# A change to a kernel

A Trainium2 kernel in Tile for eight cores. Each change is traced through the code before it is run; then its result is given, and at the end why.

## The inputs

From the reference program:

~~~python
D_MODEL = 1024
BATCH = 1
SEQ = 512
DEPTH = 1
GDN_HEADS = 8
GDN_HEAD_DIM = 128
GDN_WIDTH = GDN_HEADS * GDN_HEAD_DIM
CONV_WIDTH = 4
GDN_CHUNK = 64
FOX_HEADS = 16
FOX_HEAD_DIM = 64
FOX_WIDTH = FOX_HEADS * FOX_HEAD_DIM
FOX_BLOCK = 128
D_FF = -(-8 * D_MODEL // (3 * 256)) * 256
EPS = 1e-6
IN_SPLITS = (
    GDN_WIDTH, GDN_WIDTH, GDN_WIDTH,
    GDN_WIDTH,
    GDN_HEADS, GDN_HEADS,
    FOX_WIDTH, FOX_WIDTH, FOX_WIDTH,
    FOX_HEADS,
    FOX_WIDTH,
    D_MODEL, D_MODEL,
)
D_IN = sum(IN_SPLITS)
kernel_name = "hybrid_gdn_fox_gated_merge"
_drawn_inputs = setup_float32
def setup_float32(seed: int = 0) -> dict:
    key = jax.random.key(0)
    ks = jax.random.split(key, 20)
    f32 = jnp.float32
    def dense(k, fan_in, fan_out):
        return jax.random.normal(k, (DEPTH, fan_in, fan_out), f32) * fan_in ** -0.5
    def gain(k, n):
        return 1.0 + 0.02 * jax.random.normal(k, (DEPTH, n), f32)
    x = jax.random.normal(ks[0], (BATCH, SEQ, D_MODEL), f32)
    dt = jnp.exp(jax.random.uniform(ks[5], (DEPTH, GDN_HEADS), f32,
                                    minval=np.log(1e-3), maxval=np.log(1e-1)))
    return {
        "x": x,
        "norm_mix_w": gain(ks[1], D_MODEL),
        "w_in": dense(ks[2], D_MODEL, D_IN),
        "conv_w": jax.random.normal(ks[3], (DEPTH, CONV_WIDTH, 3 * GDN_WIDTH), f32) * CONV_WIDTH ** -0.5,
        "a_log": jnp.log(jax.random.uniform(ks[4], (DEPTH, GDN_HEADS), f32, minval=1.0, maxval=16.0)),
        "dt_bias": dt + jnp.log(-jnp.expm1(-dt)),
        "gdn_norm_w": gain(ks[6], GDN_HEAD_DIM),
        "fox_f_bias": jax.random.uniform(ks[7], (DEPTH, FOX_HEADS), f32, minval=1.0, maxval=4.0),
        "w_branch_a": dense(ks[8], GDN_WIDTH, D_MODEL),
        "w_branch_b": dense(ks[9], FOX_WIDTH, D_MODEL),
        "w_out": dense(ks[10], D_MODEL, D_MODEL),
        "norm_ffn_w": gain(ks[11], D_MODEL),
        "w_gate": dense(ks[12], D_MODEL, D_FF),
        "w_up": dense(ks[13], D_MODEL, D_FF),
        "w_down": dense(ks[14], D_FF, D_MODEL),
        "norm_final_w": 1.0 + 0.02 * jax.random.normal(ks[15], (D_MODEL,), f32),
    }
def setup_float32(seed=0):
    import zlib
    import numpy as np
    out = dict(_drawn_inputs(seed))
    spreads = {}
    factors = {'norm_mix_w': 4.354, 'gdn_norm_w': 8.0, 'norm_ffn_w': 13.378, 'norm_final_w': 8.189}
    for name, (base, spread) in spreads.items():
        noise = np.random.default_rng([zlib.crc32(name.encode()), seed]).standard_normal(out[name].shape)
        drawn = base * np.exp(spread * noise) if base else spread * noise
        out[name] = __import__('jax').numpy.asarray(drawn.astype(out[name].dtype))
    for name, factor in factors.items():
        out[name] = (out[name] * factor).astype(out[name].dtype)
    return out
def setup_inputs():
    return {k: jnp.asarray(v).astype(jnp.bfloat16) for k, v in setup_float32(0).items()}
~~~

## The kernel

This version passes the check below.

~~~python
import numpy as np
import ml_dtypes
from concourse import mybir, bass
AF = mybir.ActivationFunctionType
OP = mybir.AluOpType
BF = mybir.dt.bfloat16
F32 = mybir.dt.float32
AX = ("core_a", "core_b", "hbm")
GRP = [list(range(8))]
def input_shard_spec():
    return {
        "w_gate": (None, None, AX),
        "w_up": (None, None, AX),
        "w_down": (None, AX, None),
        "a_log": (None, AX),
        "dt_bias": (None, AX),
        "fox_f_bias": (None, AX),
    }
def _consts():
    i = np.arange(128)
    ident = np.eye(128)
    triu = (i[:, None] <= i[None, :]).astype(np.float32)
    sl = (i[:, None] > i[None, :]).astype(np.float32)
    cm = np.where(i[None, :] > i[:, None], -1e30, 0.0)
    masks = []
    for b in (1, 2, 4, 8, 16, 32, 64):
        j, c = i[:, None], i[None, :]
        m = (j // (2 * b) == c // (2 * b)) & ((c // b) % 2 == 1) & ((j // b) % 2 == 0)
        masks.append(m.astype(np.float32))
    big = np.stack([triu, sl, cm] + masks, 1).reshape(128, -1)
    return ident.astype(ml_dtypes.bfloat16), big.astype(ml_dtypes.bfloat16)
def kernel(tc, ins, outs):
    nc = tc.nc
    x = ins["x"][0]
    out = outs[0][0]
    w = ins["w_in"][0]
    V, A, PE, G = nc.vector, nc.scalar, nc.tensor, nc.gpsimd
    c_id, c_big = _consts()
    t_id = nc.inline_tensor(c_id, name="c_id")
    t_big = nc.inline_tensor(c_big, name="c_big")
    pid = nc.sync.partition_id()
    def mm(o, l, r, start, stop, tr=False):
        return PE.matmul(o, l, r, start=start, stop=stop, skip_group_check=True, is_transpose=tr or None)
    def act(o, i, f, **k):
        return A.activation(o, i, f, **k)
    def table(name):
        A.preload_act_table_set(name)
    NLE, EXP = "natural_log_exp_and_others", "exp_and_others"
    ET = mybir.EngineType
    with tc.sbuf_pool(name="sb", bufs=1) as sb, tc.psum_pool(name="ps", bufs=1) as ps, \
            tc.manual_schedule(engines={ET.PE, ET.Activation, nc.vector.engine, nc.sync.engine}):
        def T(shape, dt, name, tag=None, bufs=None):
            tag = tag or SHARE.get(name)
            if tag is None:
                return sb.tile(shape, dt, name=name)
            return sb.tile(shape, dt, name=name, tag=tag, bufs=bufs or 1)
        SHARE = {}
        for tag, names in (
                ("xt0", "lnx0"), ("xt1", "rb0"), ("xt2", "rb1"),
                ("w_k", "dn00"), ("w_v", "dn01"), ("w_q", "dn10"), ("w_z", "dn11"),
                ("w_fq", "rd00"), ("w_fk", "rd01"), ("w_fv", "rd10"), ("w_fo", "rd11"),
                ("cb0", "junk1"), ("cb1", "junk3"), ("kq", "junk0"), ("uw", "junk2"),
                ("L3", "fw10"), ("L4", "fw11"), ("L5", "rso0"), ("L6", "rso1"), ("xt3", "gu00 gu02 gu11"), ("th_k", "thz"), ("th_v", "tho"), ("egb", "sq_q"),
                ("L0", "gu01"), ("L1", "gu10"), ("L2", "gu12"),
                ("PT", "fall"), ("xn0", "HT0"), ("xn1", "HT1")):
            for n in [tag] + names.split():
                SHARE[n] = tag
        _n = [0]
        def P(tag, shape, dt=F32):
            _n[0] += 1
            return ps.tile(shape, dt, name=f"{tag}{_n[0]}", tag=tag, bufs={"tu": 3, "y": 2, "x": 3}[tag])
        zero = T([128, 512], BF, "zero")
        V.memset(zero[:], 0.0)
        eps = T([128, 2], F32, "eps")
        V.memset(eps[:, 0:1], 1e-6)
        V.memset(eps[:, 1:2], 5.12e-10)
        ones = T([128, 128], BF, "ones")
        V.memset(ones[:], 1.0)
        ones1k = T([128, 128], BF, "ones1k")
        V.memset(ones1k[:], 1.0 / 1024)
        ones128 = T([128, 128], BF, "ones128")
        V.memset(ones128[:], 1.0 / 128)
        half4 = T([128, 4], F32, "half4")
        V.memset(half4[:], -0.5)
        sgn = T([128, 4, 4], F32, "sgn")
        V.memset(sgn[:], -1.0)
        V.memset(sgn[:, :, 0:1], 1.0)
        coef = T([128, 4], F32, "coef")
        V.memset(coef[:], -1.0)
        cwr = T([128, 128], BF, "cwr")
        nfr = T([128, 128], BF, "nfr")
        nrow = T([128, 128], BF, "nrow")
        bias4 = T([128, 4], BF, "bias4")
        V.memset(bias4[:], 0.0)
        warm = P("tu", [128, 512])
        def keep_warm(n):
            for _ in range(n):
                mm(warm[:], zero[:, 0:128], zero[:], True, True)
        table(NLE)
        xt = [T([128, 1024], BF, f"xt{i}") for i in range(4)]
        ident = T([128, 128], BF, "ident")
        big = T([128, 10, 128], BF, "big")
        alog = T([128, 1], BF, "alog")
        w4 = T([128, 8, 4], BF, "w4")
        apid = nc.scalar.partition_id()
        nc.scalar.dma_start(out=nrow[0:8, :], in_=ins["norm_mix_w"][0].rearrange("(k p) -> k p", p=128))
        for c in (1, 2, 0):
            nc.scalar.dma_start(out=cwr[4 * c:4 * c + 4, :], in_=ins["conv_w"][0][:, bass.ds(apid * 128 + 1024 * c, 128)])
        nc.gpsimd.dma_start(out=bias4[:, 0:1], in_=ins["dt_bias"][0:1, 0:1].partition_broadcast(128))
        nc.gpsimd.dma_start(out=bias4[:, 2:4], in_=ins["fox_f_bias"][0:1, 0:2].partition_broadcast(128))
        nc.gpsimd.dma_start(out=alog[:], in_=ins["a_log"][0:1, 0:1].partition_broadcast(128))
        nc.gpsimd.dma_start(out=nfr[0:8, :], in_=ins["norm_ffn_w"][0].rearrange("(k p) -> k p", p=128))
        nc.gpsimd.dma_start(out=nfr[8:16, :], in_=ins["norm_final_w"].rearrange("(k p) -> k p", p=128))
        nc.gpsimd.dma_start(out=nfr[16:17, :], in_=ins["gdn_norm_w"][0:1, :])
        for i in range(2):
            nc.sync.dma_start(out=xt[i][:], in_=x[i * 128:(i + 1) * 128, :])
        nc.sync.dma_start(out=ident[:], in_=t_id[:, :])
        for i in range(2, 4):
            nc.sync.dma_start(out=xt[i][:], in_=x[i * 128:(i + 1) * 128, :])
        ws = {}
        def load_w(name, off):
            t = T([128, 8, 128], BF, "w_" + name)
            nc.sync.dma_start(out=t[:], in_=w[:, bass.ds(pid * 128 + off, 128)].rearrange("(k p) c -> p k c", p=128))
            ws[name] = t
        load_w("k", 1024)
        nc.sync.dma_start(out=w4[:, :, 0:1], in_=w[:, bass.ds(pid + 4096, 1)].rearrange("(k p) c -> p k c", p=128))
        nc.sync.dma_start(out=w4[:, :, 1:2], in_=w[:, bass.ds(pid + 4104, 1)].rearrange("(k p) c -> p k c", p=128))
        nc.sync.dma_start(out=w4[:, :, 2:4], in_=w[:, bass.ds(pid * 2 + 7184, 2)].rearrange("(k p) c -> p k c", p=128))
        nc.sync.dma_start(out=big[:].rearrange("p a b -> p (a b)"), in_=t_big[:, :])
        load_w("fk", 5136)
        load_w("v", 2048)
        load_w("q", 0)
        load_w("fq", 4112)
        load_w("z", 3072)
        load_w("fv", 6160)
        load_w("fo", 7200)
        xm = T([128, 1024], BF, "xm")
        V.memset(xm[64:128, :], 0.0)
        wa = T([128, 8, 1024], BF, "wa")
        wb = T([128, 8, 1024], BF, "wb")
        wo = T([128, 8, 1024], BF, "wo")
        wg = T([128, 8, 384], BF, "wg")
        wu = T([128, 8, 384], BF, "wu")
        wd = T([128, 3, 1024], BF, "wd")
        V.memset(wg[:, :, 352:384], 0.0)
        V.memset(wu[:, :, 352:384], 0.0)
        V.memset(wd[96:128, 2, :], 0.0)
        TRIU, SL, CM = big[:, 0, :], big[:, 1, :], big[:, 2, :]
        MASK = [big[:, 3 + i, :] for i in range(7)]
        keep_warm(9)
        xn = [T([128, 2, 8, 128], BF, f"xn{i}") for i in range(2)]
        xnT = [xn[i // 2][:, i % 2, :, :] for i in range(4)]
        ssx = T([128, 4], F32, "ssx")
        lnx = T([128, 4], F32, "lnx")
        rsx = T([128, 4], F32, "rsx")
        cols = T([128, 40], F32, "cols")
        nmw, cwc, nfw, nlw, gnw = cols[:, 0:8], cols[:, 8:20], cols[:, 20:28], cols[:, 28:36], cols[:, 36:37]
        pcl = P("tu", [128, 40])
        mm(pcl[:, 0:8], nrow[0:8, :], ident[0:8, 0:8], True, True)
        V.tensor_copy(cols[:, 0:8], pcl[:, 0:8])
        def flat(t):
            return t[:].rearrange("p a b -> p (a b)")
        def bcol(c, k, n=128):
            return c.unsqueeze(2).to_broadcast([128, k, n])
        pkh = [P("y", [128, 2, 128]) for _ in range(2)]
        def k_tile(i):
            for k in range(8):
                mm(pkh[i // 2][:, i % 2, :], ws["k"][:, k, :], xnT[i][:, k, :], i % 2 == 0 and k == 0, k == 7)
        dgs = []
        def x_scale(i):
            junk = T([128, 1024], BF, f"junk{i}")
            act(junk[:], xt[i][:], AF.Square, accum_out=ssx[:, i:i + 1])
            act(lnx[:, i:i + 1], ssx[:, i:i + 1], AF.Ln, scale=1.0 / 1024, bias=eps[:, 0:1])
            act(rsx[:, i:i + 1], lnx[:, i:i + 1], AF.Exp, scale=-0.5)
        def x_diag(i):
            dg = T([128, 128], BF, f"dg{i}", "dg", 2)
            V.tensor_scalar(dg[:], ident[:], rsx[:, i:i + 1], None, OP.mult)
            dgs.append(dg)
        def x_tr(i):
            pts = [P("x" if i % 2 == 0 else "tu", [128, 4, 128]) for _ in range(2)]
            for hh in range(2):
                for k in range(4):
                    mm(pts[hh][:, k, :], xt[i][:, (4 * hh + k) * 128:(4 * hh + k + 1) * 128], dgs[i][:], k == 0, True)
            return pts
        def x_ev(i, pts, hh, on_act):
            if on_act:
                for k in range(4):
                    act(xnT[i][:, 4 * hh + k, :], pts[hh][:, k, :], AF.Copy, scale=nmw[:, 4 * hh + k:4 * hh + k + 1])
            else:
                V.tensor_tensor(xnT[i][:, 4 * hh:4 * hh + 4, :], pts[hh][:], bcol(nmw[:, 4 * hh:4 * hh + 4], 4), OP.mult)
        pads = {}
        for name in ("k", "v", "q"):
            pads[name] = T([128, 3 + 512], BF, "pad_" + name)
            V.memset(pads[name][:, 0:3], 0.0)
        gt = T([128, 4, 4], F32, "gt")
        beta = T([128, 4], F32, "beta")
        gtri = T([128, 4, 128], BF, "gtri")
        ghl = T([128, 2, 4, 4], BF, "ghl")
        def g_tile(i):
            for k in range(8):
                mm(pg[:, i, :], xnT[i][:, k, :], w4[:, k, :], i == 0 and k == 0, k == 7)
        x_scale(0)
        x_diag(0)
        p0 = x_tr(0)
        keep_warm(3)
        x_scale(1)
        x_ev(0, p0, 0, False)
        x_diag(1)
        x_ev(0, p0, 1, False)
        p1 = x_tr(1)
        keep_warm(1)
        pcl2 = P("tu", [128, 40])
        mm(pcl2[:, 8:20], cwr[0:12, :], ident[0:12, 0:12], True, True)
        mm(pcl2[:, 20:37], nfr[0:17, :], ident[0:17, 0:17], False, True)
        act(coef[:, 0:1], alog[:], AF.Exp)
        x_scale(2)
        x_ev(1, p1, 0, False)
        V.tensor_copy(cols[:, 8:37], pcl2[:, 8:37])
        V.tensor_scalar(coef[:, 0:1], coef[:, 0:1], -1.0, None, OP.mult)
        x_scale(3)
        x_diag(2)
        x_ev(1, p1, 1, False)
        k_tile(0)
        p2 = x_tr(2)
        x_ev(2, p2, 0, False)
        k_tile(1)
        A.copy(pads["k"][:, 3:259], flat(pkh[0]))
        x_diag(3)
        p3 = x_tr(3)
        x_ev(2, p2, 1, False)
        x_ev(3, p3, 1, True)
        x_ev(3, p3, 0, False)
        pg = P("tu", [128, 4, 4])
        k_tile(2)
        for i in range(3):
            g_tile(i)
        diag = T([128, 12, 128], BF, "diag")
        for c in (1, 2, 0):
            G.tensor_tensor(diag[:, 4 * c:4 * c + 4, :], ident[:].unsqueeze(1).to_broadcast([128, 4, 128]),
                            bcol(cwc[:, 4 * c:4 * c + 4], 4), OP.mult)
        id2 = T([128, 128], BF, "id2")
        G.tensor_scalar(id2[:], ident[:], 2.0, None, OP.mult)
        hgw = T([128, 1], F32, "hgw")
        G.tensor_scalar(hgw[:], gnw, 0.5, None, OP.mult)
        hnfw = T([128, 8], F32, "hnfw")
        G.tensor_scalar(hnfw[:], nfw, 0.5, None, OP.mult)
        fq = [T([128, 512], BF, f"fq{h}") for h in range(2)]
        G.memset(fq[0][64:128, :], 0.0)
        G.memset(fq[1][0:64, :], 0.0)
        VV = [T([128, 4, 128], BF, f"V{h}") for h in range(2)]
        G.memset(VV[0][:, :, 64:128], 0.0)
        G.memset(VV[1][:, :, 0:64], 0.0)
        cqq = T([128, 128], BF, "cqq")
        G.memset(cqq[:], 1.28e-4)
        def proj_chunks(name, p, swap=False):
            for i in range(4):
                for k in range(8):
                    l, r = (xnT[i][:, k, :], ws[name][:, k, :]) if swap else (ws[name][:, k, :], xnT[i][:, k, :])
                    mm(p[:, i, :], l, r, i == 0 and k == 0, k == 7)
                if i < 3:
                    yield 0.55
        c2 = {}
        cb = [T([128, 512], F32, f"cb{h}") for h in range(2)]
        cdram = tc.dram_tile([8, 128], F32, name="cdram")
        dT = T([128, 4, 128], BF, "dT")
        ecol = T([128, 3, 4], F32, "ecol")
        sk = T([128, 4], F32, "sk")
        r2 = T([128, 4], F32, "r2")
        nbr2 = T([128, 4], F32, "nbr2")
        rk = T([128, 4], F32, "rk")
        lt = T([128, 4, 128], BF, "lt")
        Uf = []
        q2k = {}
        def gates():
            g_tile(3)
            zt = T([128, 4, 4], F32, "zt")
            na = T([128, 4, 4], F32, "na")
            V.tensor_tensor(zt[:], pg[:], bias4[:].unsqueeze(1).to_broadcast([128, 4, 4]), OP.add)
            V.scalar_tensor_tensor(flat(na), flat(zt), -1.0, flat(zt), OP.mult, OP.min)
            act(na[:], na[:], AF.Exp)
            act(na[:], na[:], AF.Ln, bias=1.0)
            V.tensor_tensor(zt[:], zt[:], sgn[:], OP.mult)
            V.scalar_tensor_tensor(flat(zt), flat(zt), 0.0, flat(na), OP.max, OP.add)
            V.tensor_tensor(gt[:], zt[:], coef[:].unsqueeze(1).to_broadcast([128, 4, 4]), OP.mult)
            table(EXP)
            act(beta[:], gt[:, :, 1], AF.Exp)
            G.tensor_copy(ghl[:, 0, :, :], gt[:].rearrange("p n j -> p j n"))
            G.tensor_tensor(ghl[:, 1, :, :], gt[:].rearrange("p n j -> p j n"), ghl[:, 0, :, :], OP.subtract)
            V.tensor_tensor(gtri[:], TRIU.unsqueeze(1).to_broadcast([128, 4, 128]), bcol(gt[:, :, 0], 4), OP.mult)
        def gdn():
            k2 = T([128, 4, 128], BF, "c2_k")
            sqk = T([128, 4, 128], BF, "sqk")
            c2["k"] = k2
            th = T([128, 512], BF, "th_k")
            pad = pads["k"]
            V.tensor_copy(pad[:, 259:515], flat(pkh[1]))
            gates()
            pcs = []
            def kconv(h):
                pc = P("tu", [128, 2, 128])
                for j in range(4):
                    mm(flat(pc), diag[:, 4 + j, :], pad[:, 256 * h + j:256 * h + j + 256], j == 0, j == 3)
                pcs.append(pc)
            kconv(0)
            yield 0.3
            kconv(1)
            yield 0.6
            pd = P("tu", [128, 4, 128])
            mm(pd[:], SL, gtri[:], True, True)
            yield 0.4
            for h in range(2):
                act(th[:, 256 * h:256 * h + 256], flat(pcs[h]), AF.Tanh, scale=0.5)
            act(dT[:], pd[:], AF.Exp)
            for h in range(2):
                sl = slice(256 * h, 256 * h + 256)
                V.scalar_tensor_tensor(flat(k2)[:, sl], th[:, sl], 1.0, flat(pcs[h]), OP.add, OP.mult)
                V.tensor_tensor(flat(sqk)[:, sl], flat(k2)[:, sl], flat(k2)[:, sl], OP.mult)
            pcol = P("y", [128, 5, 4])
            for i in range(2):
                g0, gf = ghl[:, i, 0, :], ghl[:, i, 2:4, :]
                mm(pcol[:, 0, :], TRIU, g0, i == 0, i == 1)
                mm(pcol[:, 1, :], SL, g0, False, i == 1)
                mm(pcol[:, 2, :], ones[:], g0, False, i == 1)
                mm(pcol[:, 3:5, :], TRIU, gf, False, False)
                for s in (1, 2, 3):
                    mm(pcol[:, 3:5, s:4], ones[:], gf[:, :, 0:4 - s], False, i == 1 and s == 3)
            act(ecol[:], pcol[:, 0:3, :], AF.Exp)
            negc = T([128, 8], F32, "negc")
            act(negc[:].rearrange("p (h n) -> p h n", h=2), pcol[:, 3:5, :], AF.Copy, scale=-1.0)
            nc.sync.dma_start(out=cdram[:].rearrange("m p -> p m"), in_=negc[:], allow_slow_non_contiguous=True)
            for h in range(2):
                nc.sync.dma_start(out=cb[h][:], in_=cdram[4 * h:4 * h + 4, :].rearrange("(o m) p -> o (m p)", o=1).partition_broadcast(128))
            load_w("ma", 8224)
            load_w("mb", 9248)
            for h in range(2):
                nc.sync.dma_start(out=xm[32 * h:32 * h + 32, :], in_=x[bass.ds(pid * 32 + 256 * h, 32), :])
            for t, nm in ((wb, "w_branch_b"), (wa, "w_branch_a"), (wo, "w_out")):
                for k in range(8):
                    nc.sync.dma_start(out=t[:, k, :], in_=ins[nm][0][k * 128:(k + 1) * 128, :])
            for h in range(2):
                for t, nm in ((wg, "w_gate"), (wu, "w_up")):
                    nc.sync.dma_start(out=t[:, 4 * h:4 * h + 4, 0:352],
                                      in_=ins[nm][0][512 * h:512 * h + 512, :].rearrange("(k p) c -> p k c", p=128))
            for f in range(3):
                n = 128 if f < 2 else 96
                nc.sync.dma_start(out=wd[0:n, f, :], in_=ins["w_down"][0][f * 128:f * 128 + n, :])
            yield 1.2
            pG = P("tu", [128, 4, 128])
            pss = P("y", [128, 4])
            for n in range(4):
                mm(pss[:, n:n + 1], sqk[:, n, :], ones[:, 0:1], n == 0, True)
            for n in range(4):
                mm(pG[:, n, :], k2[:, n, :], k2[:, n, :], n == 0, True)
            V.tensor_scalar(sk[:], pss[:], 4e-6, None, OP.add)
            V.reciprocal(r2[:], sk[:])
            V.scalar_tensor_tensor(nbr2[:], r2[:], -1.0, beta[:], OP.mult, OP.mult)
            G.tensor_tensor(rk[:], sk[:], half4[:], OP.pow)
            yield 0.6
            L = [None] + [T([128, 4, 128], BF, f"L{lv}") for lv in range(1, 7)]
            TUs = [[T([128, 4, 128], BF, f"tu{g}_{i}") for i in range(2)] for g in range(2)]
            idb = ident[:].unsqueeze(1).to_broadcast([128, 2, 128])
            for g in range(2):
                gs = slice(2 * g, 2 * g + 2)
                for n in (2 * g, 2 * g + 1):
                    V.scalar_tensor_tensor(lt[:, n, :], pG[:, n, :], nbr2[:, n:n + 1], dT[:, n, :], OP.mult, OP.mult)
                U1 = TUs[g][0][:, 2:4, :]
                V.tensor_tensor(U1, lt[:, gs, :], MASK[0].unsqueeze(1).to_broadcast([128, 2, 128]), OP.mult)
                V.tensor_tensor(U1, U1, idb, OP.add)
                for lv in (1, 2):
                    V.tensor_tensor(L[lv][:, gs, :], lt[:, gs, :], MASK[lv].unsqueeze(1).to_broadcast([128, 2, 128]), OP.mult)
            yield 2.2
            for lv in range(3, 7):
                G.tensor_tensor(L[lv][:], lt[:], MASK[lv].unsqueeze(1).to_broadcast([128, 4, 128]), OP.mult)
            TU = [P("tu", [128, 4, 128]) for _ in range(2)]
            for g in range(2):
                for c in range(2):
                    mm(TU[g][:, c, :], TUs[g][0][:, 2 + c, :], ident[:], c == 0, False)
                mm(TU[g][:, 2:4, :], ident[:], TUs[g][0][:, 2:4, :], False, False)
                (A.copy if g == 0 else V.tensor_copy)(TUs[g][0][:, 0:2, :], TU[g][:, 0:2, :])
                yield FILL
            for lv in range(1, 7):
                last = lv == 6
                Ys = [None, None]
                def ystage(g):
                    cur = TUs[g][(lv - 1) % 2]
                    pY = P("y", [128, 2, 128])
                    for c in range(2):
                        mm(pY[:, c, :], L[lv][:, 2 * g + c, :], cur[:, c, :], c == 0, True)
                    Y = T([128, 2, 128], BF, f"Y{lv}_{g}", f"Y{g}", 2)
                    (V.tensor_copy if g == 0 else A.copy)(Y[:], pY[:])
                    Ys[g] = Y
                def tstage(g):
                    cur, nxt, Y = TUs[g][(lv - 1) % 2], TUs[g][lv % 2], Ys[g]
                    for c in range(2):
                        if not last:
                            mm(TU[g][:, c, :], cur[:, 2 + c, :], Y[:, c, :], False, True)
                        mm(TU[g][:, 2 + c, :], Y[:, c, :], cur[:, 2 + c, :], False, True)
                    o = 2 if last else 0
                    (A.copy if g == 0 else V.tensor_copy)(nxt[:, o:4, :], TU[g][:, o:4, :])
                for st in (ystage, tstage):
                    for g in range(2):
                        st(g)
                        yield FILL
            Uf.extend(TUs[n // 2][0][:, 2 + n % 2, :] for n in range(4))
        FILL = 0.5
        hrinv = T([128, 4], F32, "hrinv")
        br = T([128, 4], F32, "br")
        esr = T([128, 4], F32, "esr")
        egb = T([128, 4, 128], BF, "egb")
        qe = T([128, 4, 128], BF, "qe")
        vk = T([128, 4, 2, 128], BF, "vk")
        kq = T([128, 4, 2, 128], BF, "kq")
        dTm = T([128, 4, 128], BF, "dTm")
        sq_q = T([128, 512], BF, "sq_q")
        zz = T([128, 512], BF, "zz")
        live = {}
        def proj(name, swap=False):
            def g():
                p = live[name] = P("x", [128, 4, 128])
                yield from proj_chunks(name, p, swap)
                yield 0.55
            return g
        def pad_ev(name):
            return lambda: A.copy(pads[name][:, 3:], flat(live[name]))
        def conv(s, name):
            def g():
                pc = live["c" + name] = P("x", [128, 512])
                for j in range(4):
                    mm(pc[:], diag[:, s * 4 + j, :], pads[name][:, j:j + 512], j == 0, j == 3)
                yield 1.05
            return g
        def conv_ev(name):
            def f():
                pc = live["c" + name]
                th = T([128, 512], BF, "th_" + name)
                act(th[:], pc[:], AF.Tanh, scale=0.5)
                o = c2[name] = T([128, 4, 128], BF, "c2_" + name)
                V.scalar_tensor_tensor(flat(o), th[:], 1.0, pc[:], OP.add, OP.mult)
            return f
        def trans(nm):
            def g():
                p = live["t" + nm] = P("x", [128, 4, 128], BF)
                for n in range(4):
                    mm(p[:, n, :], c2[nm][:, n, :], ident[:], True, True, tr=True)
                yield 0.27
            return g
        def pk_ev():
            V.scalar_tensor_tensor(hrinv[:], sk[:], 0.5, rk[:], OP.mult, OP.mult)
            V.tensor_tensor(br[:], beta[:], rk[:], OP.mult)
            V.tensor_tensor(esr[:], ecol[:, 1, :], rk[:], OP.mult)
            G.tensor_tensor(dTm[:], dT[:], TRIU.unsqueeze(1).to_broadcast([128, 4, 128]), OP.mult)
            V.tensor_tensor(vk[:, :, 1, :], live["tk"][:], bcol(ecol[:, 0, :], 4), OP.mult)
            V.tensor_tensor(kq[:, :, 0, :], live["tk"][:], bcol(esr[:], 4), OP.mult)
        def pv_ev():
            for n in range(4):
                act(vk[:, n, 0, :], live["tv"][:, n, :], AF.Copy, scale=hrinv[:, n:n + 1])
        def pe():
            p = live["e"] = P("x", [128, 4, 128])
            mm(p[:], ones[:], gtri[:], True, True)
            yield 0.27
        def pe_ev():
            act(egb[:], live["e"][:], AF.Exp)
            G.tensor_tensor(qe[:], c2["q"][:], egb[:], OP.mult)
            G.tensor_tensor(sq_q[:], flat(c2["q"]), flat(c2["q"]), OP.mult)
        def pqk():
            p = live["qk"] = P("x", [128, 4, 128])
            for n in range(4):
                mm(p[:, n, :], c2["k"][:, n, :], c2["q"][:, n, :], n == 0, True)
            yield 0.27
        def pqk_ev():
            for n in range(4):
                V.scalar_tensor_tensor(kq[:, n, 1, :], live["qk"][:, n, :], rk[:, n:n + 1], dTm[:, n, :], OP.mult, OP.mult)
        fkT = T([128, 512], BF, "fkT")
        def fk_ev():
            A.copy(fkT[:], flat(live["fk"]))
        def fq_ev():
            p = live["fq"]
            act(fq[0][0:64, :], flat(p)[0:64], AF.Copy, scale=0.125)
            act(fq[1][64:128, :], flat(p)[64:128], AF.Copy, scale=0.125)
        def fv_ev():
            p = live["fv"]
            for h in range(2):
                A.copy(VV[h][:, :, 64 * h:64 * h + 64], p[:, :, 64 * h:64 * h + 64])
        def z_ev():
            p = live["z"]
            thz = T([128, 512], BF, "thz")
            act(thz[:], flat(p), AF.Tanh, scale=0.5)
            V.scalar_tensor_tensor(zz[:], thz[:], 1.0, flat(p), OP.add, OP.mult)
        def fo_ev():
            tho = live["tho"] = T([128, 512], BF, "tho")
            act(tho[:], flat(live["fo"]), AF.Tanh, scale=0.5)
        pkb = T([128, 8, 64], BF, "pkb")
        pka = T([128, 8, 3, 64], BF, "pka")
        def mg_ev(j, nm):
            def f():
                act(pka[:, :, 1 + j, :].rearrange("p s (h f) -> p h s f", h=2), flat(live[nm]).rearrange("p (h s f) -> p h s f", h=2, s=8), AF.Tanh, scale=0.5)
                if nm == "mb":
                    table(NLE)
            return f
        def pipe(items):
            pend = None
            for it in items:
                g, ev = it if isinstance(it, tuple) else (it, None)
                first = True
                for c in g():
                    yield c
                    if first and pend:
                        pend()
                        pend = None
                    first = False
                pend = ev
            if pend:
                pend()
        nmx = T([128, 2, 4], F32, "nmx")
        sm = T([128, 2, 4], F32, "sm")
        rsm = T([128, 2, 4], F32, "rsm")
        PT = T([128, 2, 4, 512], BF, "PT")
        pms = {}
        def fS(n):
            W = 128 * (n + 1)
            def g():
                if W <= 256:
                    st = P("x", [128, 2, 256])
                for h in range(2):
                    s = st[:, h, :] if W <= 256 else P("x", [128, 512])[:]
                    live["s", h] = s
                    mm(s[:, 0:W], fq[h][:, n * 128:n * 128 + 128], fkT[:, 0:W], h == 0 or W > 256, False)
                    mm(s[:, n * 128:W], ident[:], CM, False, True)
                yield 0.3 + 0.135 * n
            def ev():
                for h in range(2):
                    s = live["s", h]
                    so = T([128, 512], F32, f"so{h}{n}", "so", 2)
                    V.tensor_tensor_reduce(so[:, 0:W], s[:, 0:W], cb[h][:, 0:W], -1.0, 1e30, OP.add, OP.min, accum_out=nmx[:, h, n:n + 1])
                    Pm = pms[h] = T([128, 512], BF, f"P{h}{n}", "Pm", 3)
                    act(Pm[:, 0:W], so[:, 0:W], AF.Exp, scale=-1.0, bias=nmx[:, h, n:n + 1], accum_out=sm[:, h, n:n + 1])
                for h in range(2):
                    V.reciprocal(rsm[:, h, n:n + 1], sm[:, h, n:n + 1])
                    V.tensor_scalar(pms[h][:, 0:W], pms[h][:, 0:W], rsm[:, h, n:n + 1], 0.5, OP.mult, OP.mult)
            return g, ev
        def fP(n):
            W = 128 * (n + 1)
            def g():
                pp = live["pp"] = P("x", [128, 2, 4, 128], BF)
                for h in range(2):
                    for m in range(n + 1):
                        mm(pp[:, h, m, :], pms[h][:, m * 128:m * 128 + 128], ident[:], True, True, tr=True)
                yield 0.14 * (n + 1)
            def ev():
                A.copy(PT[:, :, 0:n + 1, n * 128:n * 128 + 128], live["pp"][:, :, 0:n + 1, :])
            return g, ev
        def fV(half):
            q0 = 256 * half
            def g():
                pob = live["pob", half] = P("x", [128, 256])
                todo = [(h, m) for m in range(2 * half + 2) for h in range(2)]
                for i, (h, m) in enumerate(todo):
                    lo = max(q0, 128 * m)
                    mm(pob[:, lo - q0:256], VV[h][:, m, :], PT[:, h, m, lo:q0 + 256], i == 0, i == len(todo) - 1)
                yield 0.4 + 0.4 * half
            def ev():
                V.scalar_tensor_tensor(pkb[:, :, 32 * half:32 * half + 32], live["tho"][:, q0:q0 + 256].rearrange("p (s f) -> p s f", s=8), 1.0,
                                       live["pob", half][:].rearrange("p (s f) -> p s f", s=8), OP.add, OP.mult)
            return g, ev
        uw = T([128, 4, 2, 128], BF, "uw")
        at = T([128, 4, 128], BF, "at")
        ct = T([128, 4, 128], BF, "ct")
        S = [None] + [T([128, 128], BF, f"S{i}") for i in (1, 2, 3)]
        oa = [pka[:, :, 0, 32 * h:32 * h + 32] for h in range(2)]
        def gdn_uw(half):
            n0 = 2 * half
            for c in range(2):
                pu = P("tu", [128, 2, 128])
                mm(pu[:], Uf[n0 + c], vk[:, n0 + c, :, :], True, True)
                if c == 0:
                    V.tensor_scalar(uw[:, n0, :, :], pu[:], br[:, n0:n0 + 1], None, OP.mult)
                else:
                    act(uw[:, n0 + 1, :, :], pu[:], AF.Copy, scale=br[:, n0 + 1:n0 + 2])
            yield 0.5
        def gdn_tail_a(half):
            n0 = 2 * half
            pS = P("tu", [128, 2, 128])
            poa = P("tu", [128, 2, 128])
            if half == 0:
                pac = P("tu", [128, 2, 128])
                mm(pS[:, 0, :], kq[:, 0, 0, :], uw[:, 0, 0, :], True, True)
                mm(pac[:], uw[:, 1, 1, :], kq[:, 1, :, :], True, True)
                A.copy(S[1][:], pS[:, 0, :])
                V.scalar_tensor_tensor(at[:, 1, :], ident[:], ecol[:, 2, 1:2], pac[:, 0, :], OP.mult, OP.subtract)
                V.tensor_tensor(ct[:, 1, :], qe[:, 1, :], pac[:, 1, :], OP.subtract)
                mm(poa[:, 0, :], uw[:, 0, 0, :], kq[:, 0, 1, :], True, True)
                mm(poa[:, 1, :], uw[:, 1, 0, :], kq[:, 1, 1, :], False, False)
                mm(pS[:, 1, :], kq[:, 1, 0, :], uw[:, 1, 0, :], False, False)
                yield 0.6
                mm(pS[:, 1, :], at[:, 1, :], S[1][:], False, True)
                A.copy(S[2][:], pS[:, 1, :])
                mm(poa[:, 1, :], S[1][:], ct[:, 1, :], False, True)
            else:
                pac = P("tu", [128, 2, 128])
                pac3 = P("y", [128, 128])
                mm(pac[:], uw[:, 2, 1, :], kq[:, 2, :, :], True, True)
                mm(pac3[:], uw[:, 3, 1, :], kq[:, 3, 1, :], True, True)
                V.scalar_tensor_tensor(at[:, 2, :], ident[:], ecol[:, 2, 2:3], pac[:, 0, :], OP.mult, OP.subtract)
                V.tensor_tensor(ct[:, 2, :], qe[:, 2, :], pac[:, 1, :], OP.subtract)
                V.tensor_tensor(ct[:, 3, :], qe[:, 3, :], pac3[:], OP.subtract)
                mm(poa[:, 0, :], uw[:, 2, 0, :], kq[:, 2, 1, :], True, False)
                mm(poa[:, 1, :], uw[:, 3, 0, :], kq[:, 3, 1, :], False, False)
                mm(pS[:, 0, :], kq[:, 2, 0, :], uw[:, 2, 0, :], True, False)
                yield 0.6
                mm(pS[:, 0, :], at[:, 2, :], S[2][:], False, True)
                A.copy(S[3][:], pS[:, 0, :])
                mm(poa[:, 0, :], S[2][:], ct[:, 2, :], False, True)
                yield 0.5
                mm(poa[:, 1, :], S[3][:], ct[:, 3, :], False, True)
            lo = 256 * half
            sq_o = T([128, 256], BF, f"sq_o{half}")
            act(sq_o[:], flat(poa), AF.Square)
            og = T([128, 256], BF, f"og{half}")
            V.scalar_tensor_tensor(og[:], flat(poa), hgw[:], zz[:, lo:lo + 256], OP.mult, OP.mult)
            tails[half] = sq_o, og
            yield 0.6
        tails = {}
        def gdn_tail_b(half):
            lo = 256 * half
            sq_o, og = tails[half]
            prs = P("tu", [128, 256])
            mm(prs[:], cqq[:], sq_q[:, lo:lo + 256], True, False)
            mm(prs[:], ones128[:], sq_o[:], False, True)
            rso = T([128, 256], F32, f"rso{half}")
            act(rso[:], prs[:], AF.Ln, bias=eps[:, 1:2])
            rsb = T([128, 256], BF, f"rsb{half}")
            act(rsb[:], rso[:], AF.Exp, scale=-0.5)
            V.tensor_tensor(oa[half], og[:].rearrange("p (s f) -> p s f", s=8), rsb[:].rearrange("p (s f) -> p s f", s=8), OP.mult)
            yield 0.3
        def drain(*gens):
            gens = list(gens)
            while gens:
                for g in list(gens):
                    try:
                        next(g)
                    except StopIteration:
                        gens.remove(g)
        def seq(*gens):
            for g in gens:
                yield from g
        def par(*gens):
            gens = list(gens)
            while gens:
                for g in list(gens):
                    try:
                        yield next(g)
                    except StopIteration:
                        gens.remove(g)
        def weave(main, fill):
            t = 0.0
            for dt_ in main:
                t += dt_
                while t > 0:
                    c = next(fill, None)
                    if c is None:
                        t = 0.0
                        break
                    t -= c
        eb = T([128, 8, 64], BF, "eb")
        ea = T([128, 8, 3, 64], BF, "ea")
        HT = [T([128, 8, 256], BF, f"HT{h}") for h in range(2)]
        rb = [T([128, 8, 32], F32, f"rb{h}") for h in range(2)]
        h1 = [T([128, 8, 32], BF, f"h1{h}") for h in range(2)]
        def bcast(cc, i, dst, src, kind):
            kw = {"rearrange": "R p S f -> S p R f"} if kind == "a2a" else {"repeat": "R p f -> S p R f"}
            inc = cc.remote_dma_broadcast_einops(dst, src, remote_sem=cc.sems[i], **kw)
            cc.wait_inc(cc.sems[i], inc, acquire=[dst])
        def ymm(p, W_, r, start):
            for mt in range(8):
                for k in range(8):
                    mm(p[:, mt, :], W_[:, k, mt * 128:mt * 128 + 128], r(k), start and mt == 0 and k == 0, k == 7)
                if mt % 2:
                    yield 0.4
        def yphase(cc):
            pyb = P("x", [128, 8, 64])
            yield from ymm(pyb, wb, lambda k: eb[:, k, :], True)
            yb2 = T([128, 8, 64], BF, "yb2")
            V.scalar_tensor_tensor(yb2[:], ea[:, :, 2, :], 1.0, pyb[:], OP.add, OP.mult)
            php = [P("y", [128, 8, 32]) for _ in range(2)]
            for h in range(2):
                for mt in range(8):
                    mm(php[h][:, mt, :], xm[:, mt * 128:mt * 128 + 128], id2[:, 32 * h:32 * h + 32], mt == 0, False)
            pya = [P("tu", [128, 4, 64]) for _ in range(2)]
            ya2 = T([128, 8, 64], BF, "ya2")
            y2 = T([128, 8, 64], BF, "y2")
            for b in range(2):
                for m in range(4):
                    for k in range(8):
                        mm(pya[b][:, m, :], wa[:, k, (4 * b + m) * 128:(4 * b + m + 1) * 128], ea[:, k, 0, :], m == 0 and k == 0, k == 7)
                kb = slice(4 * b, 4 * b + 4)
                V.scalar_tensor_tensor(ya2[:, kb, :], ea[:, kb, 1, :], 1.0, pya[b][:], OP.add, OP.mult)
                V.tensor_tensor(y2[:, kb, :], ya2[:, kb, :], yb2[:, kb, :], OP.add)
                yield 1.1
            h1w = [T([128, 8, 32], BF, f"h1w{h}") for h in range(2)]
            sqh = [T([128, 8, 32], BF, f"sqh{h}") for h in range(2)]
            rh = [T([128, 32], F32, f"rh{h}") for h in range(2)]
            def stats(h):
                prh = P("tu", [128, 32])
                for mt in range(8):
                    mm(prh[:], ones1k[:], sqh[h][:, mt, :], mt == 0, mt == 7)
                act(rh[h][:], prh[:], AF.Ln, bias=eps[:, 0:1])
                act(rh[h][:], rh[h][:], AF.Exp, scale=-0.5)
                bcast(cc, 3 + 2 * h, rb[h][:], rh[h][:], "ag")
            for h in range(2):
                for b in range(2):
                    for mt in range(8):
                        for k in range(4 * b, 4 * b + 4):
                            mm(php[h][:, mt, :], wo[:, k, mt * 128:mt * 128 + 128], y2[:, k, 32 * h:32 * h + 32], False, k == 7)
                    yield 0.8
                V.tensor_tensor(h1w[h][:], php[h][:], bcol(hnfw[:], 8, 32), OP.mult)
                bcast(cc, 2 + 2 * h, HT[h][:], flat(h1w[h]), "ag")
                act(sqh[h][:], php[h][:], AF.Square, scale=0.5)
                act(h1[h][:], php[h][:], AF.Copy, scale=0.5)
                if h == 1:
                    stats(0)
            keep_warm_y(2)
            stats(1)
        def keep_warm_y(n):
            wt = P("x", [128, 512])
            for _ in range(n):
                mm(wt[:], zero[:, 0:128], zero[:], True, True)
        aT = {}
        def ffn_f(half, f):
            p = P(("tu", "x")[f % 2], [128, 2, 256])
            for j, W_ in enumerate((wg, wu)):
                for k in range(8):
                    mm(p[:, j, :], W_[:, k, f * 128:f * 128 + 128], HT[half][:, :, k * 32:k * 32 + 32], j == 0 and k == 0, k == 7)
                    if k == 3:
                        yield 0.5
                if j == 0:
                    yield 0.5
            gu = T([128, 2, 256], BF, f"gu{half}{f}")
            V.tensor_tensor(gu[:], p[:], flat(rb[half]).unsqueeze(1).to_broadcast([128, 2, 256]), OP.mult)
            tg = T([128, 256], BF, f"tg{half}{f}", "tg", 2)
            act(tg[:], gu[:, 0, :], AF.Tanh, scale=0.5)
            pr = T([128, 256], BF, f"pr{half}{f}", "pr", 2)
            V.tensor_tensor(pr[:], gu[:, 0, :], gu[:, 1, :], OP.mult)
            af = T([128, 256], BF, f"a{half}{f}")
            V.scalar_tensor_tensor(af[:], tg[:], 1.0, pr[:], OP.add, OP.mult)
            aT[half, f] = af
            yield 0.5
        rd = [[T([128, 8, 128], BF, f"rd{h}{j}") for j in range(2)] for h in range(2)]
        fall_ = T([128, 2, 8, 256], BF, "fall")
        fall = [fall_[:, h, :, :] for h in range(2)]
        fin = [None, None]
        def down(half, cc, s0):
            for j in range(2):
                dn = T([128, 8, 4, 32], BF, f"dn{half}{j}")
                for qq in range(2):
                    p = P("x", [128, 2, 256])
                    for f in range(3):
                        for c in range(2):
                            mt = 2 * (2 * qq + c) + j
                            mm(p[:, c, :], wd[:, f, mt * 128:mt * 128 + 128], aT[half, f][:], f == 0 and c == 0, f == 2)
                    o = dn[:, :, 2 * qq:2 * qq + 2, :].rearrange("p s q t -> p q s t")
                    i = p[:].rearrange("p q (s t) -> p q s t", s=8)
                    if qq == 0:
                        V.tensor_scalar(o, i, 0.5, None, OP.mult)
                    else:
                        act(o, i, AF.Copy, scale=0.5)
                    yield 0.8
                bcast(cc, s0 + j, rd[half][j][:], dn[:].rearrange("p s q t -> p s (q t)"), "a2a")
        def final(half, cc, s0):
            fn = P("y", [128, 2, 4, 32])
            for j in range(2):
                mm(fn[:, j, :, :], ident[:], h1[half][:].rearrange("p (q j) f -> p j q f", j=2)[:, j, :, :], j == 0, False)
            for j in range(2):
                for R in range(8):
                    mm(fn[:, j, :, :], ident[:], rd[half][j][:, R, :], False, R == 7)
                yield 0.55
            sqf = T([128, 2, 4, 32], BF, f"sqf{half}")
            act(sqf[:], fn[:], AF.Square)
            fw1 = T([128, 2, 4, 32], F32, f"fw1{half}")
            for j in range(2):
                V.tensor_tensor(fw1[:, j, :, :], fn[:, j, :, :], nlw.rearrange("p (q j) -> p j q", j=2)[:, j, :].unsqueeze(2).to_broadcast([128, 4, 32]), OP.mult)
            yield 0.6
            prf = P("x", [128, 32])
            for j in range(2):
                for q in range(4):
                    mm(prf[:], ones1k[:], sqf[:, j, q, :], j + q == 0, j + q == 4)
            rf = T([128, 32], F32, f"rf{half}")
            act(rf[:], prf[:], AF.Ln, bias=eps[:, 0:1])
            act(rf[:], rf[:], AF.Exp, scale=-0.5)
            fw = T([128, 2, 4, 32], BF, f"fw{half}")
            V.tensor_tensor(fw[:].rearrange("p j q t -> p (j q) t"), fw1[:].rearrange("p j q t -> p (j q) t"), rf[:].unsqueeze(1).to_broadcast([128, 8, 32]), OP.mult)
            yield 1.2
            pf = P("x", [128, 2, 128], BF)
            for j in range(2):
                mm(pf[:, j, :], fw[:, j, :, :].rearrange("p q t -> p (q t)"), ident[:], True, True, tr=True)
            fo_ = T([128, 2, 128], BF, f"fo_{half}")
            V.tensor_copy(fo_[:], pf[:])
            bcast(cc, s0, fall[half], flat(fo_), "ag")
            o = out[256 * half:256 * half + 256, :].rearrange("(r t) (q f) -> q t r f", t=32, q=4)
            for q in range(4):
                nc.sync.dma_start(out=o[q], in_=fall[half][32 * q:32 * q + 32, :, :])
            yield 0.1
        k_tile(3)
        fill = pipe([(proj("fk"), fk_ev), (proj("v"), pad_ev("v")), (trans("k"), pk_ev), (proj("q"), pad_ev("q")), (conv(2, "v"), conv_ev("v")),
                     (proj("fq"), fq_ev), (conv(0, "q"), conv_ev("q")), (trans("v"), pv_ev),
                     fS(0), (proj("z"), z_ev), fP(0), fS(1), (proj("fo"), fo_ev), fP(1), (pe, pe_ev), (pqk, pqk_ev), fS(2),
                     (proj("ma"), mg_ev(0, "ma")), fP(2), fS(3), (proj("mb"), mg_ev(1, "mb")), (proj("fv", True), fv_ev), fP(3),
                     fV(0), fV(1)])
        weave(seq(gdn(), gdn_uw(0), gdn_uw(1), gdn_tail_a(0), gdn_tail_a(1)), fill)
        drain(fill)
        with tc.collective(replica_groups=GRP, sems=6,
                           shared_outs=[eb[:], ea[:].rearrange("p a b c -> p a (b c)")] + [t[:] for t in HT + rb]) as cc:
            bcast(cc, 0, eb[:], pkb[:], "a2a")
            drain(par(gdn_tail_b(0), gdn_tail_b(1)))
            bcast(cc, 1, ea[:].rearrange("p r j f -> p r (j f)"), pka[:].rearrange("p r j f -> p r (j f)"), "a2a")
            drain(yphase(cc))
        table(EXP)
        with tc.collective(replica_groups=GRP, sems=6,
                           shared_outs=[t[:] for t in rd[0] + rd[1]] + fall) as cc:
            drain(seq(ffn_f(0, 0), ffn_f(0, 1), ffn_f(0, 2)))
            f10 = ffn_f(1, 0)
            weave(down(0, cc, 0), f10)
            drain(seq(f10, ffn_f(1, 1), ffn_f(1, 2)))
            table(NLE)
            fl = final(0, cc, 4)
            next(fl)
            next(fl)
            d1 = down(1, cc, 2)
            drain(par(d1, fl))
            drain(final(1, cc, 5))
~~~

## The check

Each version is built for the chip and then run in the instruction-level simulator with its race detector on. The run must end, and the outputs must be finite and agree with the reference within bounds. A version can fail by a data race, a semaphore race, a deadlock, NaN or inf, wrong values, a read of memory that it has not written, or a refusal by the build. The simulator fills memory that was never written with NaN and refuses most reads of bytes that still belong to an earlier tile. Tile gives a tile its slot at its first write; tiles of one tag take their slots in the order in which the code first writes them, while other ready work may be reordered; a deadlock over slots is found when the kernel is built.

## Change 1, to the kernel above

~~~diff
--- before.py
+++ after.py
@@ -801,10 +801,9 @@
             yield 0.1
         k_tile(3)
         fill = pipe([(proj("fk"), fk_ev), (proj("v"), pad_ev("v")), (trans("k"), pk_ev), (proj("q"), pad_ev("q")), (conv(2, "v"), conv_ev("v")),
-                     (proj("fq"), fq_ev), (conv(0, "q"), conv_ev("q")), (trans("v"), pv_ev),
-                     fS(0), (proj("z"), z_ev), fP(0), fS(1), (proj("fo"), fo_ev), fP(1), (pe, pe_ev), (pqk, pqk_ev), fS(2),
-                     (proj("ma"), mg_ev(0, "ma")), fP(2), fS(3), (proj("mb"), mg_ev(1, "mb")), (proj("fv", True), fv_ev), fP(3),
-                     fV(0), fV(1)])
+                     (proj("fq"), fq_ev), (conv(0, "q"), conv_ev("q")), (proj("z"), z_ev), (trans("v"), pv_ev), fS(0),
+                     (proj("fo"), fo_ev), fP(0), fS(1), (proj("ma"), mg_ev(0, "ma")), fP(1), (pe, pe_ev), (pqk, pqk_ev), fS(2),
+                     (proj("mb"), mg_ev(1, "mb")), fP(2), fS(3), (proj("fv", True), fv_ev), fP(3), fV(0), fV(1)])
         weave(seq(gdn(), gdn_uw(0), gdn_uw(1), gdn_tail_a(0), gdn_tail_a(1)), fill)
         drain(fill)
         with tc.collective(replica_groups=GRP, sems=6,
~~~

### Trace

1. The diff is one hunk, the `fill` item list. `(proj("z"), z_ev)` moves ahead of `trans("v")`. `proj("fo")` moves from after `fS(1)` to after `fS(0)`, `proj("ma")` from after `fS(2)` to after `fS(1)`, and `proj("mb")` from after `fS(3)` to after `fS(2)`. `pe`, `pqk` and the `fS`/`fP` items keep their relative order. Places touched: PSUM tag "x" (3 slots), tags th_k/thz and th_v/tho, `pka`, `ws["ma"]`, `table(NLE)` inside `mg_ev`, and the emission position of every later item against the main generator.

2. Do the "x" slots still suffice? `pipe` issues an item's eviction after the next item's first yield. `fS(2)` takes two tiles (W = 384) beside the pqk tile, 3 in all. `pqk_ev` is then issued, and `proj("mb")` takes the freed slot. `fS(3)` after `fP(2)` is again 2 + 1, followed by `proj("fv")`. No step needs a fourth slot, so this closes.

3. Are `pms` and PT ordered? `fS(3)`'s ev comes after fv's first chunk, and `fP(3)` comes after all of fv. `fS(0)`, `fS(1)` and `fS(2)` are each followed by a projection and then their `fP`. `fP(3)`'s ev is issued after `fV(0)`'s matmuls, but these read PT columns 0–255 only, written by `fP(0)` and `fP(1)`. Closed.

4. Does the earlier `table(NLE)` harm a later activation? After mb's Tanh remain `fS(3)`'s Exp, copies and Squares. The Trainium skill, on ScalarE's activation tables, says that `natural_log_exp_and_others` holds both exp and ln, and no Tanh follows until `table(EXP)`. This is harmless.

5. Tags: th_k is last read in `gdn()` before `yield 1.2`; thz comes at a fill sum above 13. th_v is read in v's `conv_ev`, and tho comes later. `load_w("ma")` also runs before `yield 1.2`. All hold.

6. Are the operands of the main generator still emitted in time? `weave` pulls fill until its sum reaches the main sum. Main: 0.3 + 0.6 + 0.4 + 1.2 + 0.6 + 2.2 = 5.3; two TU yields bring 1.0; six levels of four yields of `FILL` = 0.5 bring 12. `gdn()` ends at 18.3, where `gdn_uw(0)` is emitted; `gdn_uw(1)` at 18.8; `gdn_tail_a(0)` at 19.3.

7. Fill sums, old order: a `proj` is 4 × 0.55 = 2.2. fk 2.2, v 4.4, trans k 4.67, q 6.87, conv v 7.92, fq 10.12, conv q 11.17, trans v 11.44, fS(0) 11.74, z 13.94, fP(0) 14.08, fS(1) 14.515, fo 16.715, fP(1) 16.995, pe 17.265, pqk 17.535, fS(2) 18.105. `pe_ev` and `pqk_ev` were out well before 19.3.

8. New order: conv q 11.17, z 13.37, trans v 13.64, fS(0) 13.94, fo 16.14, fP(0) 16.28, fS(1) 16.715, ma 18.915, fP(1) 19.195, pe 19.465, pqk 19.735, fS(2) 20.305. At main 18.3, fill has reached 18.365, so `pv_ev` is out and `gdn_uw(0)` finds `vk` written. At 19.3, 19.195 is short, so one more pull runs `pe`'s matmul and yields at 19.465. There weave stops. `pe_ev` would run only on the next pull, and `pqk` has not begun.

9. `gdn_tail_a(0)` is now emitted up to its `yield 0.6`. Its first matmul reads `kq[:, 0, 0, :]`, written by `pk_ev`. The next, `mm(pac[:], uw[:, 1, 1, :], kq[:, 1, :, :], True, True)`, also reads `kq[:, 1, 1, :]`. The only writer is `pqk_ev`, emitted later, so no dependency on it can exist. kq shares tag "kq" with junk0 (both 2048 bytes per partition), so that half still holds junk0's bytes. `V.tensor_tensor(ct[:, 1, :], qe[:, 1, :], ...)` likewise reads `qe`, whose only writer is in `pe_ev`, also later. `poa` then reads kq's second half for chunks 0 and 1.

10. Could scheduling move the writers first? PE and Vector are in `manual_schedule`, and a writer emitted after a reader is ordered behind it. Nothing closes the suspicion.

11. Ranking: the reads of `kq[:, :, 1, :]` and `qe` ahead of their writers are certain on every schedule. The build might object to `qe` having no slot at its read, but the printed lines show no such refusal. The forecast is a read of memory never written or still another tile's.

Verdict before the run: it reads memory that it has not written, or goes out of bounds (chance of passing: 4 in 100).

### Result

The version read memory that it had not written, or went out of bounds.

~~~text
concourse.bass_interp.WorkerFailure: Worker process crashed during simulation: 1 (exit code 1), 2 (exit code 1), 3 (exit code 1), 4 (exit code 1), 5 (exit code 1), 6 (exit code 1), 7 (exit code 1), 8 (exit code 1)
Worker 1 raised RuntimeError: Attempt to read data for sbuf tensor kq_388 (id: 86) accessed memory that's potentially conflicting with
- junk0_215 (line 56, id: 54)
(The other workers' errors are in this exception's `raised`, and on stderr.)
~~~

## Trying a fix

Steps 8 and 9 found this: `kq_388` is `kq`, whose half `kq[:, :, 1, :]` has no write before `pac` reads it, and `junk0_215` is the earlier tile of tag "kq". `pqk_ev` and `pe_ev` must precede main sum 19.3; moving `pe` and `pqk` before `fS(1)` supplies both.

~~~diff
--- before.py
+++ after.py
@@ -803,5 +803,5 @@
         fill = pipe([(proj("fk"), fk_ev), (proj("v"), pad_ev("v")), (trans("k"), pk_ev), (proj("q"), pad_ev("q")), (conv(2, "v"), conv_ev("v")),
                      (proj("fq"), fq_ev), (conv(0, "q"), conv_ev("q")), (proj("z"), z_ev), (trans("v"), pv_ev), fS(0),
-                     (proj("fo"), fo_ev), fP(0), fS(1), (proj("ma"), mg_ev(0, "ma")), fP(1), (pe, pe_ev), (pqk, pqk_ev), fS(2),
+                     (proj("fo"), fo_ev), fP(0), (pe, pe_ev), (pqk, pqk_ev), fS(1), (proj("ma"), mg_ev(0, "ma")), fP(1), fS(2),
                      (proj("mb"), mg_ev(1, "mb")), fP(2), fS(3), (proj("fv", True), fv_ev), fP(3), fV(0), fV(1)])
         weave(seq(gdn(), gdn_uw(0), gdn_uw(1), gdn_tail_a(0), gdn_tail_a(1)), fill)
~~~

Fill sums become fP(0) 16.28, pe 16.55, pqk 16.82, fS(1) 17.255, ma 19.455. `pqk_ev` comes on the pull after 17.255, before `gdn_tail_a(0)` at 19.3, and `pe_ev` earlier. The new risk is `fS(2)` directly behind `fP(1)`: two "x" tiles beside `pp` make three, and `mb` follows one eviction, again three. `ma` still separates fS(1) from fP(1). A hidden fault seems unlikely. Chance of passing: 94 in 100.

The patched version passed the check.

The run confirms that evictions emitted before main sum 19.3 close the refusal; the patched version was not run on a chip. It cures the fault: the writers of `qe` and `kq[:, :, 1, :]` now precede their readers. Against change 1 it puts `fS(1)`, `ma` and `fP(1)` 0.54 later in the fill sum; z, fo, ma and mb still end at smaller fill sums than in the kernel before the change. The order still rests on yield estimates.

## Why change 1 failed

The rule is the stated check: most reads of bytes that still belong to an earlier tile are refused, this matmul's read of `kq` among them. A dependency can be drawn only from a writer already emitted, and `weave` decides emission by yield sums alone. `kq` holds its slot because `pk_ev` wrote the first half.

In the kernel before the change, `pqk_ev` came out on the pull reaching 18.655, before `gdn_uw(0)`.

A chip would be harmed (not run): with no earlier write of that half, the matmul would compute with the stale squares left by `junk0`.

The trace in hindsight. The forecast was right. Step 8 decided it, with step 9 naming the read; the sums 18.3, 19.3, 19.195 and 19.465 recount correctly.

Step 8 is false in "`pe_ev` would run only on the next pull": that pull runs `fP(1)`'s ev and the `pqk` matmul, yielding at 19.735; `pe_ev` follows on the pull after. The conclusion is unaffected.

Step 4 is false in "remain `fS(3)`'s Exp, copies and Squares": the Ln and Exp of `gdn_tail_b` and `stats` also run before `table(EXP)`, and `natural_log_exp_and_others` holds both.

The result settles the doubt in step 11: the build did not refuse `qe`. The second early read, of `qe`, is removed in the patched version because `pe_ev` comes on the pull that reaches 17.255.

To carry over. When a reordering changes a filler list that is interleaved by estimated costs, add up both sides and check that each eviction writing an operand is emitted before the main generator reads it, counting the one-item delay of evictions.
